# A change to a kernel

A Trainium2 kernel in raw Bass. Each change is traced through the code before it is run; then its result is given, and at the end why.

## The inputs

From the reference program:

~~~python
D_MODEL = 1024
BATCH = 1
SEQ = 1024
DEPTH = 2
DEC_BATCH = 8
DEC_SEQ = 1
PAST_LEN = 4096
PAGE_SIZE = 128
HEAD_DIM = 64
ROT_DIM = HEAD_DIM // 4
ROPE_THETA = 500000.0
DILATED_GROUPS = ((128, 1), (512, 4), (2048, 16))
N_GROUPS_A = len(DILATED_GROUPS)
N_HEADS_A = D_MODEL // HEAD_DIM
N_HEADS_B = D_MODEL // HEAD_DIM
N_KV_HEADS_B = 2
GQA_B = N_HEADS_B // N_KV_HEADS_B
WINDOW_B = 128
BLOCK_B = 128
D_FF = 2816
CONV_W = 3
N_MIXERS = 2
N_LAYERS_A = (DEPTH + 1) // 2
N_LAYERS_B = DEPTH // 2
ALPHA = (2.0 * DEPTH) ** 0.25
BETA = (8.0 * DEPTH) ** -0.25
LN_EPS = 1e-5
NEG_INF = -1e30
SCALE = 1.0 / math.sqrt(HEAD_DIM)
kernel_name = "hybrid_dilated_swa_sink_convffn_step"
~~~

The reference program's inputs, by name, type and shape:

~~~text
x_prompt: float32 [1, 1024, 1024]
x_sample: float32 [8, 1, 1024]
cache_a1: float32 [1, 8, 2, 128, 16, 64]
cache_a2: float32 [1, 8, 2, 512, 16, 64]
cache_a3: float32 [1, 8, 2, 2048, 16, 64]
cache_b: float32 [1, 8, 2, 128, 2, 64]
state_ffn: float32 [2, 8, 2, 2816]
w_qkv_a: float32 [1, 1024, 9216]
w_o_a: float32 [1, 1024, 1024]
w_qkv_b: float32 [1, 1024, 1280]
b_qkv_b: float32 [1, 1280]
sinks_b: float32 [1, 16]
w_o_b: float32 [1, 1024, 1024]
b_o_b: float32 [1, 1024]
w_up: float32 [2, 1024, 5632]
conv_w: float32 [2, 3, 2816]
conv_b: float32 [2, 2816]
w_down: float32 [2, 2816, 1024]
ln_g: float32 [2, 2, 1024]
ln_b: float32 [2, 2, 1024]
~~~

## The kernel

This version passes the check below. Parts that the changes do not touch are left out, as marked.

~~~python
import math
from contextlib import ExitStack
import numpy as np
import concourse.bass as bass
from concourse import mybir
F32 = mybir.dt.float32
F32R = mybir.dt.float32r
ALU = mybir.AluOpType
ACT = mybir.ActivationFunctionType
AX_X = mybir.AxisListType.X
P = 128
D = 1024
SEQ = 1024
NS = 8
T = SEQ + NS
# ... lines 16 to 26 left out
DFF = 2816
ALPHA = (2.0 * 2) ** 0.25
LN_EPS = 1e-5
SCALE = 1.0 / math.sqrt(HD)
BIG = 1e30
KT = D // P
PAIRS = NH // 2
QT = SEQ // P
FT = DFF // P
CHUNKS = ((0, 352), (352, 352), (704, T - 704))
NCH = len(CHUNKS)
CW = 352
KEYS = 128
def f32(ap):
    return ap.bitcast(F32)
# ... lines 42 to 63 left out
    pe.matmul(out, w_hi, x_hi, start=first, stop=False)
    pe.matmul(out, w_hi, x_lo, start=False, stop=False)
    return pe.matmul(out, w_lo, x_hi, start=False, stop=last)
# ... lines 67 to 107 left out
def mixer_a(nc, x_hi, x_lo, raw_ring, rows, dram, s_roll, s_stored):
    ctx = ExitStack()
    sems = []
    with ctx:
# ... lines 112 to 115 left out
        def sem(name):
            return semaphore(nc, "a_" + name, sems)
# ... lines 118 to 378 left out
        def _(act):
# ... lines 380 to 398 left out
            def exponentials(u):
                i, s = divmod(u, SUPER)
                q, g = pair_group(i)
                for j in range(2):
                    w0 = first_key(u, j)
                    for h in range(2):
                        c = g * 16 + h * 8 + 2 * s + j
                        need(act, s_masked, 4 * u + 2 * j + h + 1)
                        act.activation(sp[:, u % 2, j, h, w0:], sp[:, u % 2, j, h, w0:], ACT.Exp,
                                       bias=st[:, q % 2, c:c + 1], scale=-1.0,
# ... lines 409 to 438 left out
            def evacuate(i1, c):
# ... lines 440 to 448 left out
                bank = gb[(9 * i1 + c) % 2]
# ... lines 450 to 459 left out
            def body(u, i, s):
# ... lines 461 to 485 left out
                if u == NU - 3:
                    for half in range(2):
                        act.wait_ge(s_dmin, half + 1)
                        act.activation(probs[:, half, :], probs[:, half, :], ACT.Exp, scale=-1.0,
                                       bias=nmx[:, half:half + 1], accum_out=den[:, half:half + 1]).then_inc(s_dexp, 1)
# ... lines 491 to 558 left out
        def _(dve):
# ... lines 560 to 588 left out
            def factors(q):
# ... lines 590 to 604 left out
                dve.tensor_tensor(f_lo[:, :, :], fw[:, :, :], f32(f_hi[:, :, :]), ALU.subtract).then_inc(s_f, 1)
            def replicate_stats(w):
# ... lines 607 to 616 left out
                dve.tensor_tensor(copies2[w], cols[:, 32:48].unsqueeze(2).broadcast_to((P, 16, 16)),
                                  only2.unsqueeze(1).broadcast_to((P, 16, 16)), ALU.mult).then_inc(s_rep, 1)
            def merge_tile(q, j):
# ... lines 620 to 624 left out
                dve.tensor_tensor(fbm[:, :, :], x_bank[:, 0:NG * P].rearrange("p (g t) -> p g t", g=NG),
                                  o[:, p % 2, :, j * P:(j + 1) * P], ALU.mult).then_inc(s_fbm, 1)
                need(dve, s_fbm, k + 1)
                dve.tensor_reduce(o[:, p % 2, 0, j * P:(j + 1) * P], fbm[:, :, :].rearrange("p g t -> p t g"),
                                  op=ALU.add, axis=AX_X).then_inc(s_fbr, 1)
            def mask_scores(u):
# ... lines 631 to 633 left out
                for j in range(2):
                    w0 = first_key(u, j)
                    for h in range(2):
# ... lines 637 to 639 left out
                        dve.tensor_tensor_reduce(out=sp[:, u % 2, j, h, w0:],
                                                 in0=s_bank[h][:, 2 * P * j + w0:2 * P * (j + 1)], in1=mk,
                                                 scale=1.0, scalar=3.0e38, op0=ALU.add, op1=ALU.min,
                                                 accum_out=st[:, q % 2, c:c + 1]).then_inc(s_masked, 1)
            def turn(i1, r):
# ... lines 645 to 650 left out
                dve.tensor_tensor(rot[:, 0:width], rot[:, 0:width], sin[:, off:off + width], ALU.mult).then_inc(s_t1, 1)
# ... lines 652 to 687 left out
            def add_keys(i):
# ... lines 689 to 695 left out
                else:
                    dve.tensor_tensor(cols, cols, key_cols, ALU.add).then_inc(s_kadd, 1)
# ... lines 698 to 705 left out
            def normalise(half):
# ... lines 707 to 709 left out
                dve.tensor_scalar(probs[:, half, :], probs[:, half, :], den[:, col], None, ALU.mult).then_inc(s_dnorm, 1)
# ... lines 711 to 752 left out
            dve.tensor_tensor(ot, pv_bank[:, 0:PAIRS * NS].rearrange("p (m s) -> p m s", m=PAIRS), ot2,
                              ALU.add).then_inc(s_dot, 1)
        @block.tensor
        def _(pe):
# ... lines 757 to 924 left out
            def spread_own():
                pe.wait_ge(s_dn, 1)
                pe.wait_ge(s_pt, 2 * NU)
                for half in range(2):
                    for g in range(NG):
                        dst = pt_bank[1][:, g * PAIRS * NS:(g + 1) * PAIRS * NS].rearrange("p (m s) -> p m s", s=NS)
                        last = pe.matmul(dst[:, :, 4 * half:4 * half + 4], sel_h, dn[:, half, g], start=True, stop=True)
                last.then_inc(s_dfin, 1)
            def gather_heads(half, part):
                pe.wait_ge(s_dom, half + 1)
                dst = pv_bank[:, 0:PAIRS * NS].rearrange("p (m s) -> p m s", s=NS)
# ... lines 936 to 957 left out
FFN_BLOCKS = UP_BLOCKS + KT * len(DOWN_PIECES)
N_BLOCKS = NCH * (KT + FFN_BLOCKS)
N_STAGES = 2 * NCH
# ... lines 961 to 964 left out
ROWS_AT = NCH * KT + UP_BLOCKS + 4
def trunk_slots(layer):
    slots = [("o", c, m, 0) for c in range(NCH) for m in range(KT)]
    for c in range(NCH):
        slots += [(kind, c, m, j) for m in range(FT) for j, kind in enumerate("gu")]
        slots += [("d", c, m, j) for m in range(KT) for j in range(len(DOWN_PIECES))]
    if layer == 0:
        slots += [("p", 0, i, 0) for i in range(len(AHEAD))]
    return slots
def stage_of(kind, c):
    return c if kind == "o" else NCH + c
def stage_end(stage):
    return KT * (stage + 1) if stage < NCH else NCH * KT + FFN_BLOCKS * (stage - NCH + 1)
NORM = [("mean", 0, 0), ("center", 0, 0), ("square", 0, 0)]
NORM += [x for k in (1, 2, 3) for x in (("center", k, k), ("square", k, k), ("add", k, k + 1))]
NORM += [("fold", 0, 5), ("var", 0, 6), ("dev", 0, 6), ("inverse", 0, 6)]
NORM += [x for k in range(4) for x in (("scale", k, 7 + k), ("high", k, 7 + k), ("affine", k, 8 + k), ("low", k, 9 + k))]
# ... lines 982 to 987 stand in the diff
        return end + 2 + (10 if stage == 2 else 0)
    if stage == 0:
        return end + 2 + at + (1 if what == "var" else 0)
    if what == "affine":
        at += 0.5
    return (26, 66)[stage - 1] + int(2 * at) if stage < NCH else end + 2 + int(2 * at)
def norm_steps(b):
    for stage in range(N_STAGES - 1):
        for what, k, at in NORM:
            if norm_block(stage, what, at) == b:
                yield stage, what, k
def mixer_b_constants(rows):
    views, at = {}, 0
    for name, size in (("cos", T), ("sin", T), ("mask", 2 * P), ("ident", P), ("nsink", NH), ("bias", 2 + PAIRS)):
# ... lines 1002 to 1004 left out
def trunk(nc, x_hi, x_lo, banks, ring, rows, o_first, s_stored, dram, layer):
    ctx = ExitStack()
    sems = []
    final = layer == 1
# ... lines 1009 to 1013 left out
    with ctx:
        def sb(name, shape, dt=F32):
            return ctx.enter_context(nc.sbuf_tensor(f"t{layer}_" + name, shape, dt))
        def sem(name):
            return semaphore(nc, f"t{layer}_" + name, sems)
        g_bank, u_bank, z_bank, mean_bank, var_bank = banks[0:2], banks[2:4], banks[4:6], banks[6], banks[7]
# ... lines 1020 to 1025 left out
        rstd, mean_w = rows[:, a:a + CW], rows[:, a + CW:a + CW + P]
        sq2 = sb("sq2", [P, 2, CW])
        sq = sb("sq", [P, 2, CW])
        sums = sb("sums", [P, CW])
        sums2 = sb("sums2", [P, 2, CW])
        gbuf = sb("gbuf", [P, 2, CW + 2])
        acc = sb("acc", [P, 3, CW])
        hist = sb("hist", [P, FT, 2])
        gtail = sb("gtail", [P, FT, 2 + NS])
        state = sb("state", [P, FT, 2, NS])
        taps = sb("taps", [P, FT, 4])
        ln = sb("ln", [P, 2, 2, KT])
        bias = sb("bias", [P, KT])
        eps = sb("eps", [P, 1])
        s_const, s_bias, s_ohi, s_olo, s_set, s_next = (sem(x) for x in ("const", "bias", "ohi", "olo", "set", "next"))
        o_in = [sem(f"o_in{i}") for i in range(4)]
        w_in = [sem(f"w_in{i}") for i in range(RING)]
        s_whi, s_blk = sem("whi"), sem("blk")
        s_wlo = [sem("wlo_pool"), sem("wlo_dve")]
        s_first = sem("wlo_first")
        s_ze, s_zx, s_z, s_add, s_rows = (sem(x) for x in ("ze", "zx", "z", "add", "rows"))
        s_gev, s_hist, s_save, s_cv, s_conv, s_silu, s_mul, s_hhi, s_hlo = (
# ... lines 1048 to 1053 stand in the diff
            return parts[0][:, m, 0:n] if m < KT else parts[1][:, m - KT, 0:n]
        def prepared(parity):
            return len(range(parity, max(ready, 1), 2))
        def lowered(b):
            return b // 2 + 1 - prepared(b % 2)
        def arrived(b):
            return b // RING + 1 - (1 if b % RING < loaded else 0)
        def z_index(kind, c, m):
            return KT * stage_of(kind, c) + m
        def out_bank(kind, c, m):
            return banks[z_index(kind, c, m) % 6] if kind == "o" else z_bank[m % 2]
        def before_in_bank(kind, c, m):
            return z_index(kind, c, m) - (6 if kind == "o" else 2)
        def block_of(kind, c, m, j):
            if kind == "o":
                return KT * c + m
            base = NCH * KT + FFN_BLOCKS * c
# ... lines 1071 to 1092 left out
        def squared(stage, k, n):
            buf = (acc, sq2)[k - 2] if stage == N_STAGES - 1 and k > 1 else sq
            return buf[:, 0:2, 0:n]
        def two(ap, k, n):
            return ap[:, 2 * k:2 * k + 2, 0:n]
# ... lines 1098 to 1100 left out
        def _(sp):
# ... lines 1102 to 1126 left out
            if biased:
                sp.dma_start(bias[:, :], dram["bias_o"]).then_inc(s_bias, 16)
            for b in range(1, n_blocks):
# ... lines 1130 to 1132 left out
                if b == 3:
                    for dst, name in ((state[:, :, :, :], "state"), (taps[:, :, :], "taps"), (ln[:, :, :, :], "ln")):
                        sp.dma_start(dst, dram[name][layer]).then_inc(s_const, 16)
# ... lines 1136 to 1138 left out
                if stored(stage_of("d", c - 1)) and kind == "g" and m == 14:
# ... lines 1140 to 1142 left out
                    sp.dma_start(dram["yT"].rearrange("(m p) t -> p m t", p=P)[:, :, off:off + n],
                                 z[(NCH + store_y) % 2][:, :, 0:n]).then_inc(s_out, 16)
            if not final:
                views = mixer_b_constants(rows)
                sp.wait_ge(s_blk, N_BLOCKS)
# ... lines 1148 to 1152 left out
            if final:
                off, n = CHUNKS[NCH - 1]
                for k in range(KT // 2):
                    need(sp, s_y, KT * (N_STAGES - 1) + k + 1)
                    need(sp, s_yodd, k + 1)
                    sp.dma_start(two(dram["yT"].rearrange("(m p) t -> p m t", p=P)[:, :, off:off + n], k, n),
                                 two(z[(N_STAGES - 1) % 2], k, n)).then_inc(s_out, 16)
# ... lines 1160 to 1163 left out
        def _(act):
            def split(b):
# ... lines 1166 to 1168 left out
                act.copy(w_hi[:, b % RING, cols], raw[:, b % RING, cols]).then_inc(s_whi, 1)
            def split_o(c, q):
                src, hi, _ = o_part(c, q)
                need(act, o_in[q], 16 * c)
                act.copy(hi, src).then_inc(s_ohi, 1)
            def add_bias(b, c, m):
                n = CHUNKS[c][1]
                need(act, s_blk, b)
                act.activation(out_bank("o", c, m)[:, 0:n], out_bank("o", c, m)[:, 0:n], ACT.Identity,
                               bias=bias[:, m:m + 1]).then_inc(s_ze, 1)
# ... lines 1179 to 1182 left out
            def high_h(c, m):
                n = CHUNKS[c][1]
                act.wait_ge(s_mul, unit(c, m) + 1)
                act.copy(hidden(h_hi, m, n), acc[:, unit(c, m) % 3, 0:n]).then_inc(s_hhi, 1)
            def gate_rows(b, c, m):
                n = CHUNKS[c][1]
                act.wait_ge(s_blk, b)
                need(act, s_conv, unit(c, m) - 1)
                need(act, s_save, unit(c, m) - 1)
                act.copy(gbuf[:, m % 2, 2:2 + n], g_bank[m % 2][:, 0:n]).then_inc(s_gev, 1)
            def squares(stage, k):
                n, zz = CHUNKS[stage % NCH][1], z[stage % 2]
                act.wait_ge(s_zc, 4 * stage + k + 1)
                if k == 0:
                    need(act, s_red, 4 * stage)
                    need(act, s_var, stage)
                    act.activation(sums2[:, :, 0:n], two(zz, k, n), ACT.Square).then_inc(s_sq, 1)
                else:
# ... lines 1201 to 1207 stand in the diff
                need(act, s_norm, 4 * stage)
                act.activation(rstd[:, 0:n], var_bank[:, 0:n], ACT.Sqrt, bias=eps[:, 0:1]).then_inc(s_sd, 1)
            def high_x(stage, k):
                (off, n), part = CHUNKS[stage % NCH], stage // NCH
                act.wait_ge(s_norm, 4 * stage + k + 1)
                for m in (2 * k, 2 * k + 1):
                    if stored(stage) and stage == N_STAGES - 1 and m % 2:
                        continue
                    if stored(stage):
                        act.activation(z[stage % 2][:, m, 0:n], z[stage % 2][:, m, 0:n], ACT.Identity,
                                       scale=ln[:, part, 0, m:m + 1], bias=ln[:, part, 1, m:m + 1]).then_inc(s_y, 1)
                    else:
                        act.activation(x_hi[:, m, off:off + n], z[stage % 2][:, m, 0:n], ACT.Identity,
                                       scale=ln[:, part, 0, m:m + 1], bias=ln[:, part, 1, m:m + 1]).then_inc(s_xhi, 1)
            def norm(stage, what, k):
                if what == "square":
                    squares(stage, k)
                if what == "dev":
                    deviation(stage)
                if what == "high":
                    high_x(stage, k)
# ... lines 1229 to 1235 left out
            for b in range(n_blocks):
# ... lines 1237 to 1241 left out
                if kind == "o" and m == 6 and c + 1 < NCH:
                    for q in range(4):
                        split_o(c + 1, q)
                if kind == "g" and m > 1:
                    high_h(c, m - 2)
                if kind == "u":
                    gate_rows(b, c, m)
                    if m > 0:
                        silu(c, m - 1)
                if kind == "d" and m == 0 and j == 0:
                    silu(c, FT - 1)
                    high_h(c, FT - 2)
                if kind == "d" and m == 0 and j == 1:
                    high_h(c, FT - 1)
                if b == 8:
# ... lines 1257 to 1263 stand in the diff
            pool.memset(hist[:, :, :], 0.0).then_inc(s_set, 1)
            pool.memset(mean_w, 1.0 / D).then_inc(s_set, 1)
            pool.memset(eps[:, :], LN_EPS).then_inc(s_set, 1)
            def split(b):
                cols = slice(0, pieces(b) * P)
                pool.wait_ge(s_whi, b + 1 - ready)
                pool.tensor_tensor(w_lo[:, b % RING, cols], raw[:, b % RING, cols],
                                   f32(w_hi[:, b % RING, cols]), ALU.subtract).then_inc(s_wlo[0], 1)
            def add_z(kind, c, m):
                if m == 0:
                    return
                stage = stage_of(kind, c)
                zi, n, zp = z_index(kind, c, m), CHUNKS[c][1], stage % 2
                pool.wait_ge(s_z, zi + 1)
                if m == 1:
                    need(pool, s_mean, stage)
                else:
                    pool.wait_ge(s_add, 7 * stage + m - 1)
                first = z[zp][:, 0, 0:n] if m == 1 else sums[:, 0:n]
                pool.tensor_tensor(sums[:, 0:n], first, z[zp][:, m, 0:n], ALU.add).then_inc(s_add, 1)
            def low_h(c, m):
                n = CHUNKS[c][1]
                pool.wait_ge(s_hhi, unit(c, m) + 1)
                pool.tensor_tensor(hidden(h_lo, m, n), acc[:, unit(c, m) % 3, 0:n], f32(hidden(h_hi, m, n)),
                                   ALU.subtract).then_inc(s_hlo, 1)
            def norm(stage, what, k):
                n, zp, part = CHUNKS[stage % NCH][1], stage % 2, stage // NCH
                if what == "affine" and stored(stage) and stage == N_STAGES - 1:
                    m = 2 * k + 1
                    pool.wait_ge(s_norm, 4 * stage + k + 1)
                    pool.tensor_scalar(z[zp][:, m, 0:n], z[zp][:, m, 0:n], ln[:, part, 0, m:m + 1],
                                       ln[:, part, 1, m:m + 1], ALU.mult, ALU.add).then_inc(s_yodd, 1)
                if what == "affine" and not stored(stage):
                    for m in (2 * k, 2 * k + 1):
                        pool.wait_ge(s_xhi, KT * stage + m + 1)
                        pool.tensor_scalar(z[zp][:, m, 0:n], z[zp][:, m, 0:n], ln[:, part, 0, m:m + 1],
                                           ln[:, part, 1, m:m + 1], ALU.mult, ALU.add).then_inc(s_y, 1)
            for b in range(n_blocks):
# ... lines 1302 to 1312 left out
                if kind == "g":
                    if c == 0 and m == 0:
                        pool.wait_ge(s_set, 1)
                    if c > 0:
                        pool.wait_ge(s_save, unit(c - 1, m) + 1)
                    need(pool, s_conv, unit(c, m) - 1)
                    pool.tensor_copy(gbuf[:, m % 2, 0:2], hist[:, m, :]).then_inc(s_hist, 1)
                if kind == "u":
                    n = CHUNKS[c][1]
                    pool.wait_ge(s_gev, unit(c, m) + 1)
                    pool.wait_ge(s_hist, unit(c, m) + 1)
                    if c < NCH - 1:
                        pool.tensor_copy(hist[:, m, :], gbuf[:, m % 2, n:n + 2]).then_inc(s_save, 1)
                    else:
                        pool.tensor_copy(gtail[:, m, :], gbuf[:, m % 2, n - NS:n + 2]).then_inc(s_save, 1)
                if kind == "d" and m == 0 and j == 1:
                    low_h(c, FT - 1)
                if b == 8:
                    pool.wait_ge(s_const, 48)
# ... lines 1332 to 1339 stand in the diff
            def split(b):
                cols = slice(0, pieces(b) * P)
                dve.wait_ge(s_whi, b + 1 - ready)
                dve.tensor_tensor(w_lo[:, b % RING, cols], raw[:, b % RING, cols],
                                  f32(w_hi[:, b % RING, cols]), ALU.subtract).then_inc(s_wlo[1] if b % 2 else s_first, 1)
            def split_o(c, q):
                src, hi, lo = o_part(c, q)
                dve.wait_ge(s_ohi, 4 * (c - staged) + q + 1)
                dve.tensor_tensor(lo, src, f32(hi), ALU.subtract).then_inc(s_olo, 1)
            def residual(kind, c, m):
                zi, (off, n) = z_index(kind, c, m), CHUNKS[c]
                stage = stage_of(kind, c)
                dst = z[stage % 2][:, m, 0:n]
                if m % 2 == 0 and stage >= 2:
                    if stored(stage - 2):
                        dve.wait_ge(s_out, 16 * (stage - 2 - NCH + 1))
                    else:
                        dve.wait_ge(s_ln, 4 * (stage - 2) + m // 2 + 1)
                bank = out_bank(kind, c, m)[:, 0:n]
                if biased and kind == "o":
                    dve.wait_ge(s_ze, zi + 1)
                else:
                    dve.wait_ge(s_blk, block_of(kind, c, m, 2) + 1)
                dve.scalar_tensor_tensor(out=bank, in0=f32(x_hi[:, m, off:off + n]), scalar=ALPHA,
                                         in1=bank, op0=ALU.mult, op1=ALU.add).then_inc(s_zx, 1)
                dve.wait_ge(s_zx, zi + 1)
                dve.scalar_tensor_tensor(out=dst, in0=f32(x_lo[:, m, off:off + n]), scalar=ALPHA,
                                         in1=bank, op0=ALU.mult, op1=ALU.add).then_inc(s_z, 1)
# ... lines 1368 to 1372 left out
            def convolve(c, m):
# ... lines 1374 to 1380 left out
                if c == NCH - 1:
                    ins = dve.scalar_tensor_tensor(out=acc[:, unit(c, m) % 3, k:n], in0=gbuf[:, mp, 2 + k:2 + n], scalar=tap(m, 2),
                                                   in1=state[:, m, 0, :], op0=ALU.mult, op1=ALU.add)
                chain(c, m, 0, ins)
                ins = dve.scalar_tensor_tensor(out=a, in0=gbuf[:, mp, 1:1 + k], scalar=tap(m, 1), in1=a,
                                               op0=ALU.mult, op1=ALU.add)
                chain(c, m, 1, ins)
                dve.scalar_tensor_tensor(out=a, in0=gbuf[:, mp, 2:2 + k], scalar=tap(m, 2), in1=a,
                                         op0=ALU.mult, op1=ALU.add).then_inc(s_conv, 1)
            def gate(b, c, m):
                n, a = CHUNKS[c][1], acc[:, unit(c, m) % 3, :]
                dve.wait_ge(s_blk, b)
                dve.wait_ge(s_silu, unit(c, m) + 1)
                dve.tensor_tensor(a[:, 0:n], a[:, 0:n], u_bank[m % 2][:, 0:n], ALU.mult).then_inc(s_mul, 1)
            def center(stage, k):
                n = CHUNKS[stage % NCH][1]
                zz = two(z[stage % 2], k, n)
                dve.wait_ge(s_mean, stage + 1)
                dve.tensor_tensor(zz, zz, mean_bank[:, 0:n].unsqueeze(1).broadcast_to((P, 2, n)),
                                  ALU.subtract).then_inc(s_zc, 1)
            def add_squares(stage, k):
# ... lines 1402 to 1408 stand in the diff
                dve.tensor_tensor(sums2[:, 0, 0:n], sums2[:, 0, 0:n], sums2[:, 1, 0:n], ALU.add).then_inc(s_red, 1)
            def inverse(stage):
                n = CHUNKS[stage % NCH][1]
                dve.wait_ge(s_sd, stage + 1)
                dve.reciprocal(rstd[:, 0:n], rstd[:, 0:n]).then_inc(s_rstd, 1)
            def scale(stage, k):
# ... lines 1415 to 1420 stand in the diff
                off, n = CHUNKS[stage % NCH]
                dve.wait_ge(s_y, KT * stage + 2 * k + 2)
                dve.tensor_tensor(two(x_lo[:, :, off:off + n], k, n), two(z[stage % 2], k, n),
                                  f32(two(x_hi[:, :, off:off + n], k, n)), ALU.subtract).then_inc(s_ln, 1)
            def norm(stage, what, k):
                if what == "center":
                    center(stage, k)
                if what == "add":
                    add_squares(stage, k)
                if what == "fold":
                    fold_squares(stage)
                if what == "inverse":
                    inverse(stage)
                if what == "scale":
                    scale(stage, k)
                if what == "low" and not stored(stage):
                    low_x(stage, k)
            def sample_rows():
                taps_of = lambda i: taps[:, :, i].unsqueeze(2).broadcast_to((P, FT, NS))
                old, new = state[:, :, 0, :], state[:, :, 1, :]
                dve.tensor_tensor(old, old, taps_of(0), ALU.mult).then_inc(s_rows, 1)
                dve.wait_ge(s_rows, 1)
                dve.tensor_tensor(old, old, taps_of(3), ALU.add)
                dve.tensor_tensor(new, new, taps_of(1), ALU.mult).then_inc(s_rows, 1)
                dve.wait_ge(s_rows, 2)
                dve.tensor_tensor(old, old, new, ALU.add).then_inc(s_rows, 1)
# ... lines 1447 to 1452 left out
            for b in range(n_blocks):
# ... lines 1454 to 1456 left out
                if kind == "o" and m == 6 and c + 1 < NCH:
                    for q in range(4):
                        split_o(c + 1, q)
                if kind == "u":
                    convolve(c, m)
                    if m > 0:
                        gate(b - 1, c, m - 1)
                if kind == "d" and m == 0 and j == 0:
                    gate(b, c, FT - 1)
                if b == 8:
                    dve.wait_ge(s_const, 48)
                if b == ROWS_AT:
                    sample_rows()
                for stage, what, k in norm_steps(b):
# ... lines 1471 to 1479 stand in the diff
            def keep_busy(n):
                for _ in range(n):
                    pe.matmul(var_bank[:, 0:CW], x_hi[:, 0, 0:P], x_hi[:, 1, 0:CW], start=True, stop=True)
            if not staged:
                keep_busy(12)
            def operands(b):
                kind, c, m, j = slots[b]
                off, n = CHUNKS[c]
                if kind == "o":
                    if m == 0 and c > 0:
                        pe.wait_ge(s_olo, 4 * (c - staged) + 4)
                    need(pe, s_z, before_in_bank(kind, c, m) + 1)
                    return out_bank(kind, c, m), h_hi[c % 2][:, 0:KT, 0:n], h_lo[c % 2][:, 0:KT, 0:n]
                if kind == "g":
# ... lines 1494 to 1496 left out
                    if c == 0 and m < 2:
                        pe.wait_ge(s_z, NCH * KT - 6 + m + 1)
                    return g_bank[m % 2], x_hi[:, :, off:off + n], x_lo[:, :, off:off + n]
                if kind == "u":
                    need(pe, s_mul, unit(c, m) - 1)
                    if c == 0 and m < 2:
                        pe.wait_ge(s_z, NCH * KT - 4 + m + 1)
                    return u_bank[m % 2], x_hi[:, :, off:off + n], x_lo[:, :, off:off + n]
                k0, nk = KT * j, DOWN_PIECES[j]
                if m == 0:
                    pe.wait_ge(s_hlo, FT * c + k0 + nk)
# ... lines 1508 to 1511 left out
            def multiply(b):
                kind, c, m, j = slots[b]
                n, nk, wp = CHUNKS[c][1], pieces(b), b % RING
                first, last_block = kind != "d" or j == 0, kind != "d" or j == 2
# ... lines 1516 to 1525 left out
                last.then_inc(s_blk, 1)
            def project_ahead(b):
                i, wp = slots[b][2], b % RING
                pe.wait_ge(s_wlo[b % 2], lowered(b))
                for c in range(2):
                    off, n = CHUNKS[c]
                    if i == 2:
                        pe.wait_ge(s_z, N_STAGES * KT - 1 + c)
                    for kt in range(KT):
                        cols = slice(kt * P, (kt + 1) * P)
                        last = product(pe, banks[2 * i + c][:, 0:n], w_hi[:, wp, cols], w_lo[:, wp, cols],
                                       x_hi[:, kt, off:off + n], x_lo[:, kt, off:off + n], kt == 0, kt == KT - 1)
                        if (i, c, kt) == MEAN_AT:
                            norm(N_STAGES - 1, "mean")
                        if (i, c, kt) == VAR_AT:
                            norm(N_STAGES - 1, "var")
                last.then_inc(s_blk, 1)
            def norm(stage, what):
                n = CHUNKS[stage % NCH][1]
                if what == "mean":
                    if stage == 0:
                        pe.wait_ge(s_set, 3)
                    pe.wait_ge(s_add, 7 * (stage + 1))
                    need(pe, s_zc, 4 * stage)
                    pe.matmul(mean_bank[:, 0:n], mean_w, sums[:, 0:n], start=True, stop=True).then_inc(s_mean, 1)
                if what == "var":
# ... lines 1552 to 1566 stand in the diff
    with ctx:
        def sb(name, shape, dt=F32):
            return ctx.enter_context(nc.sbuf_tensor("b_" + name, shape, dt))
        def sem(name):
            return semaphore(nc, "b_" + name, sems)
        raw, w_hi, w_lo = ring
        views = mixer_b_constants(rows)
        cos, sin, mask, ident, nsink, bias = (views[name] for name in ("cos", "sin", "mask", "ident", "nsink", "bias"))
        o = sb("o", [P, 2, SEQ - CW])
        ot = sb("d_ot", [P, PAIRS, NS])
        o_hi, o_lo = o_first
        k_hi = sb("k_hi", [P, SEQ], F32R)
# ... lines 1579 to 1623 left out
        (s_scores, s_masked, s_min, s_shift, s_probs, s_es, s_den, s_rden, s_normed, s_ptr, s_pt, s_pv,
         s_oev) = (sem(x) for x in ("scores", "masked", "min", "shift", "probs", "es", "den", "rden",
# ... lines 1626 to 1628 left out
        (s_dcon, s_dk, s_dvs, s_dz, s_dkey, s_dmin, s_dexp, s_des, s_dstep, s_dnorm, s_dtr, s_dpts, s_dn, s_dval, s_dom,
         s_dfin, s_dot) = (sem("d_" + x) for x in ("con", "k", "vs", "z", "key", "min", "exp", "es", "step", "norm", "tr", "pts",
# ... lines 1631 to 1682 left out
        def _(sp_e):
# ... lines 1684 to 1702 left out
            for dst, src in ((vb, dram["cache_b"][:, 1].rearrange("b k f -> k b f")), (diag, dram["diag1"]),
                             (sel_h, dram["sel_h"]), (own[:, :, :], dram["own"]), (own_x[:, :, :, :], dram["own_x"]),
                             (sink[:, :], dram["sink_rows"])):
                sp_e.dma_start(dst, src).then_inc(s_dcon, 16)
# ... lines 1707 to 1731 left out
        def _(act):
            def split(b):
                act.wait_ge(w_in[slot(b)], 16 * ((b - 3) // 2 + 1))
                act.wait_ge(s_gemm, b - 1 if b < 5 else 3 * (b - 3))
                act.copy(w_hi[:, slot(b)], raw[:, slot(b)]).then_inc(s_whi, 1)
            def prepare(b):
                act.wait_ge(w_in[1], 16 * (3 + RING - b))
                act.wait_ge(s_gemm, (LEAD + 3 * (PAIRS - 2), LEAD + 3 * (PAIRS - 3), 1)[b])
                act.copy(w_hi[:, b], raw[:, 1]).then_inc(s_whi, 1)
            def evacuate_v(ch):
# ... lines 1742 to 1745 left out
                act.activation(vt[:, off:off + width], src[:, 0:width], ACT.Identity, bias=bias[:, AHEAD[V]:AHEAD[V] + 1]).then_inc(s_vt, 1)
            def evacuate(r):
# ... lines 1748 to 1753 left out
                act.activation(ev[:, r % 2, 0:width], src[:, 0:width], ACT.Identity, bias=bias[:, b:b + 1],
                               scale=1.0 if is_key(r) else -SCALE).then_inc(s_evac, 1)
            def high(r):
# ... lines 1757 to 1766 left out
                act.copy(place(r, k_hi, q_hi), qp[:, r % 2, 0:n]).then_inc(s_rhi, 1)
            def turned_probs(s):
                for i in range(2):
# ... lines 1770 to 1772 left out
                    act.copy(pt[s % 2][:, i, c0:], pt_bank[i][:, c0:]).then_inc(s_pt, 1)
# ... lines 1774 to 1785 left out
            def exponentials(s):
                need(act, s_min, s + 1)
                for i in range(2):
                    w0 = first_key(s, i)
                    for h in range(2):
                        act.activation(sp[:, s % 3, i, h, w0:], sp[:, s % 3, i, h, w0:], ACT.Exp,
                                       bias=nm[:, s % 3, i, h:h + 1], scale=-1.0,
# ... lines 1793 to 1810 left out
            act.copy(v[:, 0:4].rearrange("p a b c -> p (a b c)"), v_bank[0][:, :]).then_inc(s_vev, 1)
            for r in (7, 8):
                high(r)
            def body(s):
# ... lines 1815 to 1823 left out
                if s < NSTEP:
                    exponentials(s)
                    if s == 0:
                        act.wait_ge(s_vtr, 2)
                        act.copy(v[:, 4:8].rearrange("p a b c -> p (a b c)"), v_bank[1][:, :]).then_inc(s_vev, 1)
# ... lines 1829 to 1832 left out
                if s == NSTEP - 2:
                    act.wait_ge(s_dmin, 1)
                    for half in range(2):
                        act.activation(probs[:, half, 1:], gemm_bank[:, half * kc + 1:(half + 1) * kc], ACT.Exp, scale=-1.0,
                                       bias=nmx[:, half:half + 1], accum_out=dden[:, half:half + 1]).then_inc(s_dexp, 1)
                    act.activation(des, dts, ACT.Exp).then_inc(s_des, 1)
                if s == NSTEP:
                    act.wait_ge(s_dtr, 1)
                    act.copy(pts, gemm_bank[:, 0:2 * P].rearrange("p (h c) -> p h c", h=2)).then_inc(s_dpts, 1)
            steps(body)
        @block.gpsimd
        def _(pool):
            def split(b):
                need(pool, s_whi, b - 2)
                need(pool, s_wlo, b - 3)
                pool.tensor_tensor(w_lo[:, slot(b)], raw[:, slot(b)], f32(w_hi[:, slot(b)]), ALU.subtract).then_inc(s_wlo, 1)
            def prepare(b):
                pool.wait_ge(s_whi, NBLK - 3 + RING - b)
                pool.tensor_tensor(w_lo[:, b], raw[:, 1], f32(w_hi[:, b]), ALU.subtract).then_inc(s_wlo, 1)
            def rotate(r):
                off, width, n = tokens(r)
                need(pool, s_evac, r + 1)
                pool.tensor_tensor(t2[:, 0:width], ev[:, r % 2, 0:width], cos[:, off:off + width],
                                   ALU.mult).then_inc(s_t2, 1)
# ... lines 1857 to 1860 left out
                pool.tensor_tensor(qp[:, r % 2, 0:width], rot[:, 0:width], t2[:, 0:width], ALU.add).then_inc(s_qp, 1)
            def cosine(r):
# ... lines 1863 to 1867 left out
                pool.tensor_tensor(qp[:, r % 2, 0:width], ev[:, r % 2, 0:width], cos[:, off:off + width],
                                   ALU.mult).then_inc(s_t2, 1)
            def low(r):
# ... lines 1871 to 1873 left out
                pool.tensor_tensor(place(r, k_lo, q_lo), qp[:, r % 2, 0:n], f32(place(r, k_hi, q_hi)),
                                   ALU.subtract).then_inc(s_rlo, 1)
# ... lines 1876 to 1894 left out
        def _(dve):
            swap = [i ^ (ROT // 2) if i < ROT else i for i in range(32)]
            def split(b):
                need(dve, s_whi, b - 2)
                dve.tensor_tensor(w_lo[:, slot(b)], raw[:, slot(b)], f32(w_hi[:, slot(b)]), ALU.subtract).then_inc(s_wlo, 1)
            def rotate(r):
# ... lines 1901 to 1905 left out
                dve.tensor_tensor(rot[:, 0:width], rot[:, 0:width], sin[:, off:off + width], ALU.mult).then_inc(s_t1, 1)
            def rotate_early(r):
# ... lines 1908 to 1911 left out
                dve.tensor_tensor(qp[:, r % 2, 0:width], rot[:, 0:width], qp[:, r % 2, 0:width], ALU.add).then_inc(s_qp, 1)
            def low_o(s):
# ... lines 1914 to 1918 left out
                dve.tensor_tensor(o_lo[:, n, a:b], weighed(s)[:, 0:b - a], f32(o_hi[:, n, a:b]), ALU.subtract).then_inc(s_low, 1)
            def mask_scores(s):
# ... lines 1921 to 1936 left out
                dve.tensor_tensor(ts[:, s % 3], nm[:, s % 3], sink, ALU.subtract).then_inc(s_shift, 1)
            def invert(s):
                need(dve, s_probs, 4 * s + 4)
                need(dve, s_es, s + 1)
                dve.tensor_tensor(den[:, s % 3], den[:, s % 3], es[:, s % 3], ALU.add).then_inc(s_den, 1)
# ... lines 1942 to 1944 left out
                for i in range(2):
                    w0 = first_key(s, i)
                    for h in range(2):
                        dve.tensor_scalar(sp[:, s % 3, i, h, w0:], sp[:, s % 3, i, h, w0:],
                                          rden[:, s % 3, i, h:h + 1], None, ALU.mult).then_inc(s_normed, 1)
            dve.tensor_scalar(nsink[:, :], nsink[:, :], -1.0, None, ALU.mult)
            dve.tensor_scalar(bias[:, 2:], bias[:, 2:], -SCALE, None, ALU.mult).then_inc(s_prep, 1)
# ... lines 1952 to 1962 left out
            def smallest():
# ... lines 1964 to 1969 left out
                dve.tensor_tensor(dts, nmx, sink[:, 0:1].broadcast_to((P, 2)), ALU.add).then_inc(s_dmin, 1)
# ... lines 1971 to 2023 left out
        def _(pe):
# ... lines 2025 to 2110 left out
            def value_products():
# ... lines 2112 to 2118 left out
                dst = gemm_bank[:, 0:PAIRS * NS].rearrange("p (m s) -> p m s", s=NS)
# ... lines 2120 to 2122 left out
            def gather_heads():
                pe.wait_ge(s_dom, 1)
                dst = gemm_bank[:, PAIRS * NS:2 * PAIRS * NS].rearrange("p (m s) -> p m s", s=NS)
# ... lines 2126 to 2156 left out
def roll_pieces(dram, it):
    pieces = []
    for g, rows in ((2, 8), (1, 1), (0, 1), (3, 1)):
        src, dst = (dram["cache_b"], dram["roll_b"]) if g == 3 else (dram[f"cache{g}"], dram[f"roll{g}"])
# ... lines 2161 to 2174 left out
def build(nc, dram):
    x_hi = nc.alloc_sbuf_tensor("x_hi", [P, KT, T], F32R)
    x_lo = nc.alloc_sbuf_tensor("x_lo", [P, KT, T], F32R)
    raw = nc.alloc_sbuf_tensor("raw", [P, RING, KT * P], F32)
    rows = nc.alloc_sbuf_tensor("rows", [P, 2 * NG * T], F32)
# ... lines 2180 to 2182 left out
    banks = [nc.alloc_psum_tensor(f"bank{i}", [P, 512], F32) for i in range(8)]
# ... lines 2184 to 2276 left out
def kernel(**inputs):
# ... lines 2278 to 2281 left out
    dram = {k: nc.dram_tensor(k, v.shape, F32, kind="ExternalInput").ap() for k, v in ins.items()}
    dram.update({k: nc.dram_tensor(k, s, F32, kind="ExternalOutput").ap() for k, s in OUTPUTS.items()})
    dram.update({k: nc.dram_tensor(k, s, F32, kind="Internal").ap() for k, s in SCRATCH.items()})
# ... lines 2285 to 2302 left out
~~~

## The check

Each version is built for the chip and then run in the instruction-level simulator with its race detector on. The run must end, and the outputs must be finite and agree with the reference within bounds. A version can fail by a data race, a semaphore race, a deadlock, NaN or inf, wrong values, a read of memory that it has not written, or a refusal by the build. The simulator fills memory that was never written with NaN and refuses most reads of bytes that still belong to an earlier tile.

## Change 1, to the kernel above

~~~diff
--- before.py
+++ after.py
@@ -982,6 +982,7 @@
 NORM.sort(key=lambda x: x[2])
 LAST = [("mean", 0)] + [(x, k) for x in ("center", "square") for k in range(4)] + [("add", k) for k in (1, 2, 3)]
 LAST += [("fold", 0), ("var", 0), ("dev", 0), ("inverse", 0)] + [(x, k) for x in ("scale", "high", "affine", "low") for k in range(4)]
+ENDED = [(x, k) for x in ("scale", "high", "affine") for k in range(4)]
 def norm_block(stage, what, at):
     end = stage_end(stage)
     if what == "mean":
@@ -1048,6 +1049,10 @@
             sem(x) for x in ("gev", "hist", "save", "cv", "conv", "silu", "mul", "hhi", "hlo"))
         s_mean, s_zc, s_sq, s_red, s_var, s_sd, s_rstd, s_norm, s_xhi, s_y, s_yodd, s_ln, s_out = (
             sem(x) for x in ("mean", "zc", "sq", "red", "var", "sd", "rstd", "norm", "xhi", "y", "yodd", "lnd", "out"))
+        end = N_STAGES - 1
+        s_tail, s_delta, s_dsq, s_dcopy, s_less, s_var_in = (
+            sem(x) for x in ("tail", "delta", "delta_sq", "delta_copy", "less", "var_in"))
+        last_block = N_BLOCKS - 1
         def unit(c, m):
             return FT * c + m
         def hidden(parts, m, n):
@@ -1201,7 +1206,23 @@
                     if stage == N_STAGES - 1 and k == 2:
                         act.wait_ge(s_hlo, NCH * FT)
                     need(act, s_red, 4 * stage + (0 if stage == N_STAGES - 1 else k - 1))
-                    act.activation(squared(stage, k, n), two(zz, k, n), ACT.Square).then_inc(s_sq, 1)
+                    if final and stage == end and k == 3:
+                        act.activation(squared(stage, k, n)[:, 0], zz[:, KT - 2, 0:n], ACT.Square).then_inc(s_sq, 1)
+                    else:
+                        act.activation(squared(stage, k, n), two(zz, k, n), ACT.Square).then_inc(s_sq, 1)
+            def load_root():
+                act.wait_ge(s_save, NCH * FT)
+                act.activation(gbuf[:, 0, 0:1], eps[:, 0:1], ACT.Sqrt)
+            def end_of_norm():
+                n = CHUNKS[NCH - 1][1]
+                act.wait_ge(s_z, KT * N_STAGES)
+                act.wait_ge(s_red, 4 * N_STAGES)
+                act.activation(sq[:, 0, 0:n], z[end % 2][:, KT - 1, 0:n], ACT.Square).then_inc(s_sq, 1)
+                act.wait_ge(s_delta, 1)
+                act.activation(sq[:, 1, 0:n], banks[0][:, 0:n], ACT.Square).then_inc(s_dsq, 1)
+                act.copy(sq2[:, 0, 0:n], banks[0][:, 0:n]).then_inc(s_dcopy, 1)
+                act.wait_ge(s_var_in, 1)
+                act.activation(rstd[:, 0:n], sums[:, 0:n], ACT.Sqrt, bias=eps[:, 0:1]).then_inc(s_sd, 1)
             def deviation(stage):
                 n = CHUNKS[stage % NCH][1]
                 act.wait_ge(s_var, stage + 1)
@@ -1257,7 +1278,14 @@
                     act.wait_ge(s_const, 48)
                 for stage, what, k in norm_steps(b):
                     norm(stage, what, k)
-            for what, k in LAST:
+                if final and b == last_block - 2:
+                    load_root()
+                if final and b == last_block - 1:
+                    for k in range(4):
+                        squares(end, k)
+            if final:
+                end_of_norm()
+            for what, k in ENDED if final else LAST:
                 norm(N_STAGES - 1, what, k)
         @block.gpsimd
         def _(pool):
@@ -1332,8 +1360,14 @@
                 for stage, what, k in norm_steps(b):
                     norm(stage, what, k)
             if final:
-                add_z("d", NCH - 1, KT - 1)
-            for what, k in LAST:
+                n = CHUNKS[NCH - 1][1]
+                pool.wait_ge(s_dcopy, 1)
+                pool.wait_ge(s_delta, 2)
+                for k in (2, 3):
+                    zz = two(z[end % 2], k, n)
+                    pool.tensor_tensor(zz, zz, sq2[:, 0, 0:n].unsqueeze(1).broadcast_to((P, 2, n)),
+                                       ALU.subtract).then_inc(s_less, 1)
+            for what, k in ENDED if final else LAST:
                 norm(N_STAGES - 1, what, k)
         @block.vector
         def _(dve):
@@ -1402,7 +1436,47 @@
                 n = CHUNKS[stage % NCH][1]
                 dve.wait_ge(s_sq, 4 * stage + k + 1)
                 need(dve, s_red, 4 * stage + k - 1)
+                if final and stage == end and k == 3:
+                    dve.tensor_tensor(sums2[:, 0, 0:n], sums2[:, 0, 0:n], squared(stage, k, n)[:, 0], ALU.add).then_inc(s_red, 1)
+                    return
                 dve.tensor_tensor(sums2[:, :, 0:n], sums2[:, :, 0:n], squared(stage, k, n), ALU.add).then_inc(s_red, 1)
+            def center_seven():
+                off, n = CHUNKS[NCH - 1]
+                zz, shift = z[end % 2], -KT / (KT - 1)
+                dst = zz[:, KT - 1, 0:n]
+                dve.tensor_scalar(dst, f32(x_hi[:, KT - 1, off:off + n]), ALPHA, None, ALU.mult).then_inc(s_tail, 1)
+                dve.wait_ge(s_tail, 1)
+                dve.scalar_tensor_tensor(out=dst, in0=f32(x_lo[:, KT - 1, off:off + n]), scalar=ALPHA, in1=dst,
+                                         op0=ALU.mult, op1=ALU.add).then_inc(s_tail, 1)
+                dve.wait_ge(s_mean, N_STAGES)
+                for k in range(3):
+                    dve.scalar_tensor_tensor(out=two(zz, k, n), in0=mean_bank[:, 0:n].unsqueeze(1).broadcast_to((P, 2, n)),
+                                             scalar=shift, in1=two(zz, k, n), op0=ALU.mult, op1=ALU.add).then_inc(s_zc, 1)
+                dve.scalar_tensor_tensor(out=zz[:, KT - 2, 0:n], in0=mean_bank[:, 0:n], scalar=shift, in1=zz[:, KT - 2, 0:n],
+                                         op0=ALU.mult, op1=ALU.add).then_inc(s_zc, 1)
+                dve.wait_ge(s_tail, 2)
+                dve.scalar_tensor_tensor(out=dst, in0=mean_bank[:, 0:n], scalar=shift, in1=dst,
+                                         op0=ALU.mult, op1=ALU.add).then_inc(s_tail, 1)
+                for k in (1, 2, 3):
+                    add_squares(end, k)
+                fold_squares(end)
+            def less_delta(k):
+                n = CHUNKS[NCH - 1][1]
+                zz = two(z[end % 2], k, n)
+                dve.tensor_tensor(zz, zz, banks[1][:, 0:n].unsqueeze(1).broadcast_to((P, 2, n)), ALU.subtract)
+            def end_of_norm():
+                n = CHUNKS[NCH - 1][1]
+                dst = z[end % 2][:, KT - 1, 0:n]
+                dve.wait_ge(s_blk, N_BLOCKS)
+                dve.wait_ge(s_tail, 3)
+                dve.tensor_tensor(dst, dst, out_bank("d", NCH - 1, KT - 1)[:, 0:n], ALU.add).then_inc(s_z, 1)
+                dve.wait_ge(s_delta, 2)
+                less_delta(0)
+                dve.wait_ge(s_var, N_STAGES)
+                dve.wait_ge(s_dsq, 1)
+                dve.tensor_tensor(sums[:, 0:n], var_bank[:, 0:n], sq[:, 1, 0:n], ALU.subtract).then_inc(s_var_in, 1)
+                less_delta(1)
+                inverse(end)
             def fold_squares(stage):
                 n = CHUNKS[stage % NCH][1]
                 dve.wait_ge(s_red, 4 * stage + 3)
@@ -1415,6 +1489,8 @@
                 n = CHUNKS[stage % NCH][1]
                 zz = two(z[stage % 2], k, n)
                 dve.wait_ge(s_rstd, stage + 1)
+                if final and stage == end and k > 1:
+                    dve.wait_ge(s_less, k - 1)
                 dve.tensor_tensor(zz, zz, rstd[:, 0:n].unsqueeze(1).broadcast_to((P, 2, n)),
                                   ALU.mult).then_inc(s_norm, 1)
             def low_x(stage, k):
@@ -1471,9 +1547,11 @@
                     norm(stage, what, k)
                 for tile in tile_due(b):
                     residual(*tile)
+                if final and b == last_block - 1:
+                    center_seven()
             if final:
-                residual("d", NCH - 1, KT - 1)
-            for what, k in LAST:
+                end_of_norm()
+            for what, k in ENDED if final else LAST:
                 norm(N_STAGES - 1, what, k)
         @block.tensor
         def _(pe):
@@ -1552,15 +1630,31 @@
                     pe.wait_ge(s_red, 4 * (stage + 1))
                     need(pe, s_sd, stage)
                     pe.matmul(var_bank[:, 0:n], mean_w, sums2[:, 0, 0:n], start=True, stop=True).then_inc(s_var, 1)
+            def mean_of_seven():
+                n = CHUNKS[NCH - 1][1]
+                pe.wait_ge(s_add, 7 * end + KT - 2)
+                pe.wait_ge(s_zc, 4 * end)
+                pe.matmul(mean_bank[:, 0:n], mean_w, sums[:, 0:n], start=True, stop=True).then_inc(s_mean, 1)
+            def end_of_norm():
+                n = CHUNKS[NCH - 1][1]
+                pe.wait_ge(s_red, 4 * N_STAGES)
+                pe.wait_ge(s_sd, end)
+                pe.matmul(var_bank[:, 0:n], mean_w, sums2[:, 0, 0:n], start=True, stop=False)
+                pe.wait_ge(s_z, KT * N_STAGES)
+                for bank in banks[0:2]:
+                    pe.matmul(bank[:, 0:n], mean_w, z[end % 2][:, KT - 1, 0:n], start=True, stop=True).then_inc(s_delta, 1)
+                pe.wait_ge(s_sq, 4 * N_STAGES + 1)
+                pe.matmul(var_bank[:, 0:n], mean_w, sq[:, 0, 0:n], start=False, stop=True).then_inc(s_var, 1)
             for b in range(N_BLOCKS):
                 for stage, what, k in norm_steps(b):
                     norm(stage, what)
+                if final and b == last_block - 1:
+                    mean_of_seven()
                 multiply(b)
             for b in range(N_BLOCKS, n_blocks):
                 project_ahead(b)
             if final:
-                for what, k in LAST:
-                    norm(N_STAGES - 1, what)
+                end_of_norm()
 def mixer_b(nc, x_hi, x_lo, banks, ring, rows, o_first, s_stored, dram):
     ctx = ExitStack()
     sems = []
~~~

### Trace

1. Hunks in order. New list `ENDED` (scale, high, affine, four k each). Six semaphores `s_tail, s_delta, s_dsq, s_dcopy, s_less, s_var_in`, with `end` = 5 and `last_block` = 227. ACT: a half-width square for k=3, `load_root` at b=225, squares at b=226, and `end_of_norm`. Pool: the last `add_z` goes and two subtractions from `sq2` arrive. DVE: `add_squares` k=3, `center_seven`, `less_delta`, `end_of_norm`, an `s_less` wait in `scale`. PE: `mean_of_seven` before block 226 and `end_of_norm`, on banks 0, 1, 6 and 7.

2. Numbers. NCH=3, KT=8, FT=22, six stages. The last chunk has n = 1032-704 = 328. UP_BLOCKS is 44 and there are three down pieces, so FFN_BLOCKS=68 and N_BLOCKS=3·76=228. Block 224 is (d,2,6,2); blocks 225 to 227 are the three pieces of tile 7. The layer 1 list has no "p" slots.

3. Is the algebra right? `mean_w` is 1/1024, so `mean_bank` is sum7/1024. Times `shift` = -8/7 that is minus the mean of seven tiles, m7. Tile 7 becomes ALPHA·x - m7, then the bank is added: z7 - m7. Over all 1024 elements the sum of (z - m7) is that of tile 7 alone, so `mean_w` times tile 7 is delta. Variance is the mean square minus delta²: `var_bank - sq[:, 1]`. Every tile loses delta once: DVE k=0,1, Pool k=2,3. The result equals the old formula.

4. Squares. k=0 fills both halves of `sums2`. k=1 and 2 add both halves, and k=3 adds only tile 6 into half 0. The fold joins them. Tile 7 enters through `sq[:, 0]` with `start=False` on `var_bank`. The Trainium skill's PSUM page says `first_mm` clears only its own bank's bits, so the two matmuls to banks 0 and 1 in between leave bank 7's bits set. The last matmul adds, as intended.

5. Counts. `s_zc`: 20 before, then three pairs and one single, 24; ACT's k=3 waits for 24. `s_sq`: 24 after the squares, 25 with tile 7, and PE waits for `4 * N_STAGES + 1` = 25. `s_red`: 21, 22, 23, fold 24. `s_mean`: 6. `s_var`: the opening matmul has no increment, the closing one gives 6. `s_z`: 47 after tile 6, 48 from `end_of_norm`. `s_sd` 6, `s_rstd` 6. `s_add` ends at 35+6 = 41, which is what PE asks; no printed wait needs 42 in the final layer, since PE's `norm(5, "mean")` is no longer called there.

6. Does iteration 226 lock up? PE waits `s_add` 41 before block 226. Pool's sixth add needs `s_z` 47, from the residual of tile 6, which needs block 224 only. DVE's `center_seven` then waits for `s_mean` 6, ACT's squares wait for `s_zc`, and DVE's adds wait for `s_sq`. Nothing in that chain needs block 226. Even if the split of 227 stands after it on DVE or ACT, it is only late. One condition is hidden: `tile_due` must issue tile 6 at b ≤ 226, since `center_seven` follows `tile_due(b)` of 226. Its body, and Pool's schedule of adds, are left out. Tile 7, whose last block is 227, was drained directly after the loop, which fits a short delay; an issue at 225 or 226 works.

7. Same-engine hazards on DVE. Tile 7: write, `wait_ge(s_tail, 1)`, second write, `wait_ge(s_tail, 2)`, third, then `s_tail` 3 before the bank is added. Tile 6 was written by DVE, but `s_mean` follows from its `s_z` through Pool and PE. `less_delta` has no increment; does `scale(0)` read stale bytes? Between them stands `inverse`, and `scale` waits on its `s_rstd` increment. The VectorE page says the semaphore or even one intervening DVE op removes the stale read. Closed for k=0 and 1; k=2,3 wait for `s_less` 1 and 2.

8. Pool overwrites tiles 6 and 7. Readers of tile 7 are PE's two delta matmuls (`s_delta` 2) and ACT's Square, queued before the copy that gives `s_dcopy`; the ScalarE queue is strict FIFO, and the bank copy also follows the wait on `s_delta`. Is FIFO start enough for completion? Square increments `s_sq` ahead of two more ACT instructions of equal width, and it streams its input before they do. Its read precedes Pool's write. Tiles 4 to 6 were last read by squares that `s_red` 24 covers.

9. Buffer reuse. `sq` is rewritten after `s_red` 24, so `add_squares(1)` is over. `sq2` likewise. `acc` for k=2 waits for `s_hlo` 66. `sums` is overwritten by DVE after `s_mean` 6, hence after PE's read. `rstd` is written after `s_var_in`, which DVE gives long after stage 4's scales. Tile 7 of z[1] had its stage 3 store awaited by the even-tile residuals of stage 5.

10. `load_root` writes `gbuf[:, 0, 0:1]`. Its last user is unit 64: Pool's save is covered by `s_save` 66. The convolution's read comes before the `silu` of that unit, which ACT already issued; the silu wait is left out, though `high_h`'s printed wait on `s_mul` follows the convolution too. `eps` was read by ACT before.

11. PSUM. Banks 0 and 1 were read as gate banks only by ACT; those reads led to `s_hlo` and the down products. ACT reads bank 0 while PE writes bank 1; DVE reads only bank 1 after `s_delta` 2. DVE reads bank 7 after `s_var` 6. PE overwrites bank 6 after `s_zc` 20 and bank 7 after `s_sd` 5. No pair shares a bank unordered.

12. Legality. Each DVE op has at most one PSUM input; Pool touches only SBUF. The three-dimensional broadcast in `scalar_tensor_tensor` is new; the Trainium skill does not say how many dimensions that form takes, though only two free dimensions are used. `multiply` assigns its own local `last_block`, so no clash arises. Twelve semaphores are added over two trunks; the helper and total are left out.

13. Weighing. No fault is found. The riskiest new access is Pool's in-place write of tile 7, closed by `pool.wait_ge(s_delta, 2)` and `s_dcopy`. What remains is a hang if `tile_due` is later than thought, or a refusal of an operand or semaphore count. A pass is forecast.

Verdict before the run: it passes the check (chance of passing: 80 in 100).

### Result

The version passed the check. It also gave the right result on a Trainium2 chip.

## Why change 1 passed

A near version failed with a data race:

~~~text
PsumBankConflict: PSUM bank conflict (core 0): Activation READ(bank0) and the earlier DVE READ(bank0) both use PSUM bank 0, partitions 0-31, and nothing orders them: the earlier instruction is DVE instruction #3199 and engine Activation is only synchronized with DVE instructions through #3198.
Prior Instruction I-34585 : DVE TensorTensor wait:S[t1_delta]>=1 out=[dt.float32@rows_set+2816:[[6192, 128], [352, 2], [1, 328]]] in=[dt.float32@rows_set+2816:[[6192, 128], [352, 2], [1, 328]], dt.float32@bank0_set:[[512, 128], [0, 2], [1, 328]]] op=AluOpType.subtract 
[cut]
~~~

From that version to this one:

~~~diff
--- before.py
+++ after.py
@@ -1363,4 +1363,5 @@
                 n = CHUNKS[NCH - 1][1]
                 pool.wait_ge(s_dcopy, 1)
+                pool.wait_ge(s_delta, 2)
                 for k in (2, 3):
                     zz = two(z[end % 2], k, n)
@@ -1463,5 +1464,5 @@
                 n = CHUNKS[NCH - 1][1]
                 zz = two(z[end % 2], k, n)
-                dve.tensor_tensor(zz, zz, banks[0][:, 0:n].unsqueeze(1).broadcast_to((P, 2, n)), ALU.subtract)
+                dve.tensor_tensor(zz, zz, banks[1][:, 0:n].unsqueeze(1).broadcast_to((P, 2, n)), ALU.subtract)
             def end_of_norm():
                 n = CHUNKS[NCH - 1][1]
@@ -1470,5 +1471,5 @@
                 dve.wait_ge(s_tail, 3)
                 dve.tensor_tensor(dst, dst, out_bank("d", NCH - 1, KT - 1)[:, 0:n], ALU.add).then_inc(s_z, 1)
-                dve.wait_ge(s_delta, 1)
+                dve.wait_ge(s_delta, 2)
                 less_delta(0)
                 dve.wait_ge(s_var, N_STAGES)
@@ -1641,5 +1642,6 @@
                 pe.matmul(var_bank[:, 0:n], mean_w, sums2[:, 0, 0:n], start=True, stop=False)
                 pe.wait_ge(s_z, KT * N_STAGES)
-                pe.matmul(banks[0][:, 0:n], mean_w, z[end % 2][:, KT - 1, 0:n], start=True, stop=True).then_inc(s_delta, 1)
+                for bank in banks[0:2]:
+                    pe.matmul(bank[:, 0:n], mean_w, z[end % 2][:, KT - 1, 0:n], start=True, stop=True).then_inc(s_delta, 1)
                 pe.wait_ge(s_sq, 4 * N_STAGES + 1)
                 pe.matmul(var_bank[:, 0:n], mean_w, sq[:, 0, 0:n], start=False, stop=True).then_inc(s_var, 1)
~~~

Both ACT and DVE need delta at the same time. ACT squares and copies it with `act.activation(sq[:, 1, 0:n], banks[0][:, 0:n], ACT.Square)` and `act.copy(sq2[:, 0, 0:n], banks[0][:, 0:n])`, while DVE subtracts it from tiles 0 and 1 in `less_delta(0)`. In the near version both took it from bank 0. The message names a DVE subtract that waits for `t1_delta>=1` and reads `bank0_set`, and an Activation read of bank 0, with nothing ordering them. Two reads are enough: the PSUM page makes any two of TensorE, ScalarE and VectorE on one bank and quadrant at once a collision, reads against reads included.

Here PE writes delta twice, `for bank in banks[0:2]:`, and DVE reads `banks[1]`. ACT keeps bank 0. DVE's `dve.wait_ge(s_delta, 2)` holds its read until the bank 1 matmul is done. ACT starts at `s_delta` 1, which is safe because the matmul still running then writes bank 1.

The second matmul also reads tile 7, which Pool overwrites at k=3. `s_dcopy` covers ACT's reads and the first matmul but not the second, so `pool.wait_ge(s_delta, 2)` closes the new read. Without that line a race is likely; not run.

The trace in hindsight. The forecast was right. Step 11 decided it: ACT on bank 0, DVE on bank 1 after `s_delta` 2, which is the separation whose absence the near version's message reports. Step 8 covers the other line that came with the second matmul, Pool's wait for `s_delta` 2. The counts hold on recounting: 228 blocks, `s_sq` 25, `s_red` 24, `s_z` 48, `s_add` 41. Step 6 rested on the left-out body of `tile_due` and Pool's schedule of adds, step 10 on a left-out silu wait, and step 12 on an unseen semaphore total and operand rule. The pass settles the hang, the semaphore total and the operand form as far as the check and this chip run go.

To carry over. When a PSUM result gains readers on two engines, check that each engine reads its own bank or that a semaphore orders the reads, since two reads of one bank and quadrant collide. When the result is duplicated to separate them, check that whoever overwrites the matmul's SBUF operand waits for the last copy's increment.
